# A change to a kernel

A Trainium2 kernel in raw Bass. Each change is traced through the code before it is run; then its result is given, and at the end why.

## The inputs

From the reference program:

~~~python
D_MODEL = 1024
BATCH = 1
SEQ = 2048
DEPTH = 1
N_META = 16
RWKV_WIDTH = D_MODEL // 2
HEAD_DIM = 64
RWKV_HEADS = RWKV_WIDTH // HEAD_DIM
W_LORA = 64
A_LORA = 64
G_LORA = 128
RWKV_PROJ = 3 * RWKV_WIDTH + W_LORA + A_LORA + G_LORA
RWKV_SPLITS = [RWKV_WIDTH, 2 * RWKV_WIDTH, 3 * RWKV_WIDTH, 3 * RWKV_WIDTH + W_LORA, 3 * RWKV_WIDTH + W_LORA + A_LORA]
GN_EPS = 64e-5
S5_WIDTH = D_MODEL // 2
S5_GROUP = 16
S5_GROUPS = S5_WIDTH // S5_GROUP
S5_STATE = 64
N_BRANCH = 2
PROJ_WIDTH = RWKV_PROJ + S5_WIDTH + N_BRANCH * D_MODEL
D_FF = 2816
CONV_W = 3
RMS_EPS = 1e-6
kernel_name = "rwkv7_s5_gated_hybrid_block"
~~~

The reference program's inputs, by name, type and shape:

~~~text
x: float32 [1, 2048, 1024]
meta_tokens: float32 [16, 1024]
norm_mix_pre: float32 [1, 1024]
norm_mix_post: float32 [1, 1024]
w_in: float32 [1, 1024, 4352]
rwkv_shift_mu: float32 [1, 1792]
rwkv_w0: float32 [1, 512]
rwkv_w_up: float32 [1, 64, 512]
rwkv_a0: float32 [1, 512]
rwkv_a_up: float32 [1, 64, 512]
rwkv_g_up: float32 [1, 128, 512]
rwkv_k_k: float32 [1, 512]
rwkv_k_a: float32 [1, 512]
rwkv_r_k: float32 [1, 8, 64]
rwkv_ln_gain: float32 [1, 512]
rwkv_ln_bias: float32 [1, 512]
rwkv_w_branch: float32 [1, 512, 1024]
s5_lambda_re: float32 [1, 32, 64]
s5_lambda_im: float32 [1, 32, 64]
s5_log_dt: float32 [1, 32]
s5_b_re: float32 [1, 32, 64, 16]
s5_b_im: float32 [1, 32, 64, 16]
s5_c_re: float32 [1, 32, 16, 64]
s5_c_im: float32 [1, 32, 16, 64]
s5_d: float32 [1, 512]
s5_w_glu: float32 [1, 512, 2048]
w_out: float32 [1, 1024, 1024]
norm_ffn_pre: float32 [1, 1024]
norm_ffn_post: float32 [1, 1024]
ffn_w_up: float32 [1, 1024, 5632]
ffn_conv_w: float32 [1, 3, 2816]
ffn_conv_b: float32 [1, 2816]
ffn_w_down: float32 [1, 2816, 1024]
~~~

## The kernel

This version passes the check below. Parts that the changes do not touch are left out, as marked.

~~~python
import math
from contextlib import ExitStack
import concourse.bass as bass
from concourse import mybir
F32 = mybir.dt.float32
F32R = mybir.dt.float32r
BF16 = mybir.dt.bfloat16
ALU = mybir.AluOpType
ACT = mybir.ActivationFunctionType
P = 128
D_MODEL, SEQ, N_META = 1024, 2048, 16
T = N_META + SEQ
KD = D_MODEL // P
SLOTS = 2
RMS_EPS, GN_EPS = 1e-6, 64e-5
RWKV_WIDTH, HEAD_DIM = D_MODEL // 2, 64
PAIRS = RWKV_WIDTH // P
# ... lines 18 to 35 left out
N_TOK = T // N_BLOCKS
COLUMNS = (("mu", M_RWKV), ("w0", PAIRS), ("a0", PAIRS), ("k_k", PAIRS), ("k_a", PAIRS), ("r_k", PAIRS), ("ln_g", PAIRS),
           ("ln_b", PAIRS), ("ffn_pre", KD), ("conv_w", CONV_W * M_FF), ("conv_b", M_FF))
COL = {name: sum(n for _, n in COLUMNS[:j]) for j, (name, _) in enumerate(COLUMNS)}
# ... lines 40 to 52 left out
    rows_loaded, gain_loaded, squares_done, std_ready, rstd_ready, unit_ready, turned, hi_ready, lo_ready, eps_ready = sems(
        name, [("rows_loaded", ROWS), "gain_loaded", "squares_done", "std_ready", "rstd_ready", "unit_ready", "turned",
               "hi_ready", "lo_ready", "eps_ready"])
    with ExitStack() as ctx:
        sb = lambda n, shape, dt: ctx.enter_context(nc.sbuf_tensor(f"{name}_{n}", shape, dt))
# ... lines 58 to 60 left out
        squares = sb("squares", [P, D_MODEL], BF16)
        stat = sb("stat", [P, ROWS, 3], F32)
        eps = sb("eps", [P, 1], F32)
        block = ctx.enter_context(nc.Block())
# ... lines 65 to 68 left out
        def _(sp):
            for t, at, n in TILES:
                if t >= ROWS:
                    sp.wait_ge(unit_ready, t - ROWS + 1)
                sp.dma_start(rows[0:n, t % ROWS, :], src[at:at + n, :]).then_inc(rows_loaded[t % ROWS], 16)
                if t == 0:
                    sp.dma_start(gains[:], gain_rows).then_inc(gain_loaded, 16)
# ... lines 76 to 119 left out
        def _(pe):
            for t, at, n in TILES:
                pe.wait_ge(unit_ready, t + 1)
                if t >= TURNS:
                    pe.wait_ge(lo_ready, t - TURNS + 1)
                for k in range(KD):
                    mm = nc.tensor.transpose(turned_ps(t, n)[:, k, :], unit[0:n, t % UNITS, k * P:(k + 1) * P], ident[0:n, 0:n])
                mm.then_inc(turned, 1)
# ... lines 128 to 133 left out
def in_projection(nc, name, sems, psum, x_hi, x_lo, w_tiles, mu, s5_small, s5_bc, s5_tab, s5_u, s5_y, rwkv_out, gate_out, ident):
# ... lines 135 to 145 left out
    G, H, C, N = S5_GROUPS, S5_GROUP, S5_CHUNK, S5_CHUNKS
# ... lines 147 to 151 left out
    with ExitStack() as ctx:
        sb = lambda n, shape, dt=F32: ctx.enter_context(nc.sbuf_tensor(f"{name}_{n}", shape, dt))
# ... lines 154 to 190 left out
        block = ctx.enter_context(nc.Block())
# ... lines 192 to 418 left out
        def _(dve):
# ... lines 420 to 537 left out
            def tables(k):
                gs = bass.ds(2 * k, TWO)
                mult, sub, add = ALU.mult, ALU.subtract, ALU.add
# ... lines 541 to 618 left out
            def tile(m, i, v, kind):
# ... lines 620 to 626 left out
                if kind == "rwkv":
# ... lines 628 to 633 left out
                    V.scalar_tensor_tensor(mixed[:, v, :], mixed[:, v, :], mu[:, bass.ds(r, 1)], pre[:, 2:2 + T],
                                           ALU.mult, ALU.add).then_inc(mixed_ready, 1)
# ... lines 636 to 644 left out
            tile_loop(dve, tile, scan_begins)
def rwkv_prepare(nc, name, sems, psum, proj, lora, cols, prep, bonus_out, gate_out, chunk_decay):
    (loaded, lora_loaded, lora_ready, constants_ready, zeroed, ones_ready,
# ... lines 648 to 664 stand in the diff
    WIDE = SPAN[0]
    with ExitStack() as ctx:
        sb = lambda n, shape, dt=F32: ctx.enter_context(nc.sbuf_tensor(f"{name}_{n}", shape, dt))
        ups = sb("ups", [P, 2, RWKV_WIDTH])
# ... lines 669 to 677 stand in the diff
        one_less = sb("one_less", [P, PAIRS])
        block = ctx.enter_context(nc.Block())
        col = lambda key, j: cols[:, COL[key] + j:COL[key] + j + 1]
# ... lines 681 to 685 left out
        blocks = lambda t: t.rearrange("p (n c) -> p n c", n=BLOCKS)
        ORDER = ("w", "a", "g", "bonus", "norm")
        banks_of = lambda which, s, n: banks((ORDER.index(which) + s) % 2, n)
        @block.sync
        def _(sp):
            tokens = lambda h: slice(START[h], START[h] + SPAN[h])
            def load(s, j, h, n):
                if s >= RKV_SLOTS:
                    sp.wait_ge(bonus_ready, s - RKV_SLOTS + 1)
                sp.dma_start(rkv[:, s % RKV_SLOTS, :, 0:n], proj[j:3 * PAIRS:PAIRS, :, tokens(h)].rearrange("a p t -> p a t")).then_inc(loaded[s % RKV_SLOTS], 16)
            sp.dma_start(ups[:], lora).then_inc(lora_loaded, 16)
            sp.dma_start(low[:], proj[3 * PAIRS:3 * PAIRS + 2].rearrange("a p t -> p a t")).then_inc(lora_loaded, 16)
# ... lines 698 to 705 stand in the diff
                sp.wait_ge(bonus_ready, s + 1)
                sp.dma_start(bonus_out[j][:, tokens(h)], bonus[:, h, 0:n]).then_inc(bonus_stored[h], 16)
                for unit in units(s + RKV_SLOTS, min(s + RKV_SLOTS + 1, UNITS)):
                    load(*unit)
            for h in range(2):
                for stored in (gate_stored, roles_stored, bonus_stored):
                    sp.wait_ge(stored[h], 16 * PAIRS)
        @block.tensor
# ... lines 714 to 751 left out
        def _(act):
# ... lines 753 to 755 left out
            def first_steps(s, j, h, n):
# ... lines 757 to 760 left out
                nc.scalar.activation(blocks(sig[:, h, 0:n]), banks_of("w", s, n), ACT.Sigmoid, bias=col("w0", j)).then_inc(sig_ready, 1)
                act.wait_ge(a_summed, s + 1)
                if s >= 2:
                    act.wait_ge(kk_a, s - 1)
                nc.scalar.activation(blocks(a[:, h, 0:n]), banks_of("a", s, n), ACT.Sigmoid, bias=col("a0", j)).then_inc(a_ready, 1)
# ... lines 766 to 775 stand in the diff
                nc.scalar.activation(work[:, h, 0:n], kk[:, h, 0:n], ACT.Square).then_inc(kk_squared, 1)
            for unit in units(0, 2):
                first_steps(*unit)
            for s, j, h, n in units():
# ... lines 780 to 783 left out
                nc.scalar.activation(sig[:, h, 0:n], cs[:, h, 0:n], ACT.Exp, scale=-DECAY).then_inc(decay_exp, 1)
                nc.scalar.activation(cs_prev[:, h, 0:n], cs_prev[:, h, 0:n], ACT.Exp, scale=-DECAY).then_inc(prev_exp, 1)
                act.wait_ge(decay_exp, s + 1)
                nc.scalar.activation(cs[:, h, 0:n], cs[:, h, 0:n], ACT.Exp, scale=DECAY).then_inc(grow_exp, 1)
# ... lines 788 to 794 left out
        def _(dve):
# ... lines 796 to 826 left out
            for s, j, h, n in units():
                r, v = rkv[:, s % RKV_SLOTS, 0, 0:n], rkv[:, s % RKV_SLOTS, 2, 0:n]
                kk_, work_, a_, bonus_ = kk[:, h, 0:n], work[:, h, 0:n], a[:, h, 0:n], bonus[:, h, 0:n]
# ... lines 830 to 839 left out
                V.tensor_tensor(role[:, h, ROLE_K, 0:n], bonus_, cs[:, h, 0:n], ALU.mult).then_inc(role_k, 1)
                dve.wait_ge(norm_inverted, s + 1)
                V.tensor_tensor(kk_, kk_, work_, ALU.mult).then_inc(kk_normed, 1)
                dve.wait_ge(kk_normed, s + 1)
                dve.wait_ge(prev_exp, s + 1)
                V.scalar_tensor_tensor(role[:, h, ROLE_A, 0:n], kk_, -1.0, cs_prev[:, h, 0:n], ALU.mult, ALU.mult).then_inc(role_a, 1)
                V.tensor_tensor(kk_, kk_, a_, ALU.mult).then_inc(kk_a, 1)
                dve.wait_ge(kk_a, s + 1)
                V.tensor_tensor(role[:, h, ROLE_B, 0:n], kk_, cs[:, h, 0:n], ALU.mult).then_inc(role_b, 1)
                for unit in units(s + 2, min(s + 3, UNITS)):
                    dve.wait_ge(role_b, s + 1)
# ... lines 851 to 873 stand in the diff
        heads_ar = sb("heads_ar", [P, 4, 2, PAIRS, 2, S])
        heads_bkv = sb("heads_bkv", [P, LANES, 3, PAIRS, 2, S])
        grams = sb("grams", [P, 4, 3, PAIRS, P])
        toks = sb("toks", [P, 4, 3, PAIRS, P])
        pairs_ar = sb("pairs_ar", [P, LANES, PAIRS, 2, S])
        l_t = sb("l_t", [P, LANES, PAIRS, P])
        x = sb("x", [P, LANES, PAIRS, P])
        q = sb("q", [P, LANES, PAIRS, P])
# ... lines 882 to 887 left out
        y_bd = sb("y_bd", [P, PAIRS, 2, HEAD_DIM])
        stat = sb("stat", [P, 4, PAIRS])
        eps = sb("eps", [P, 1])
        flat = sb("flat", [P, 2, PAIRS, LANES * S])
        post = sb("post", [P, 2, 2, PAIRS, LANES * S])
        block = ctx.enter_context(nc.Block())
        LEVELS, FIRST_LEVELS = 5, 3
        WIDE = LANES * S
# ... lines 896 to 899 left out
        MASKED = 9
        LX, XQ = (0, 2), (1, 3)
# ... lines 902 to 907 stand in the diff
            if not isinstance(c, int) or c > 0:
                eng.wait_ge(sem, per * c)
        def seen(g, lane):
            return g - 1 if lane == 0 else g
        def chunk_of(g, lane):
            return 2 * g - 1 if lane == 0 else 2 * g
        def first(c):
            return isinstance(c, int) and c == 0
        def groups(eng, step):
            step(0, 0, 0, (1,), BOTH)
            with eng.Fori(0, (GROUPS - 3) // 2) as i:
                step(2 * i + 1, 1, i, BOTH, BOTH)
                step(2 * i + 2, 0, i + 1, BOTH, BOTH)
            step(GROUPS - 2, 1, (GROUPS - 3) // 2, BOTH, BOTH)
            step(GROUPS - 1, 0, (GROUPS - 1) // 2, BOTH, ())
        @block.sync
        def _(sp):
# ... lines 925 to 931 left out
            def load_pre(g, lane):
# ... lines 933 to 936 left out
                for q, r in enumerate((ROLE_A, ROLE_R)):
                    sp.dma_start(pairs_ar[:, lane, :, q, S - n:S], prep[r][:, :, bass.ds(t0, n)].rearrange("j p t -> p j t")).then_inc(pre_loaded[lane], 16)
                for q, src in enumerate((prep[ROLE_B], prep[ROLE_K], v_dram)):
                    load(heads_bkv[:, lane, q], src, t0, n, pre_loaded[lane])
            def load_main(g, parity, lane):
                c, v = chunk_of(g, lane), slot(parity, lane)
                t0, n = tokens_of(c)
                again = not isinstance(g, int) or c >= 4
                if again:
                    sp.wait_ge(w_done, c - 3)
                load(heads_ar[:, v, 0], prep[ROLE_A], t0, n, a_loaded[v])
                if again:
                    sp.wait_ge(y_done, c - 3)
                load(heads_ar[:, v, 1], prep[ROLE_R], t0, n, r_loaded[v])
# ... lines 951 to 981 stand in the diff
            T_ = nc.tensor
            pre_role = lambda lane, r, j: heads_bkv[:, lane, {ROLE_B: 0, ROLE_K: 1, ROLE_V: 2}[r], j].rearrange("p h c -> p (h c)")
            main_role = lambda v, r, j: heads_ar[:, v, {ROLE_A: 0, ROLE_R: 1}[r], j].rearrange("p h c -> p (h c)")
            def grams_of(lane, v, k):
                at(pe, pre_loaded[lane], 128, k, 128)
# ... lines 987 to 1002 left out
            def lx(lane, v, k, l):
# ... lines 1004 to 1011 left out
            def xq(lane, v, k, l, last):
# ... lines 1013 to 1023 left out
            def turn_x(lane, v, k, l):
# ... lines 1025 to 1028 left out
            def main_w(g, parity, lane, loads, pairs):
                c, v, k = chunk_of(g, lane), slot(parity, lane), seen(g, lane)
                if pairs[0] == 0:
                    before = loads - 1 if v == slot(0, 0) else loads
                    pe.wait_ge(a_loaded[v], 32 * before + 32)
                    at(pe, toks_ready[lane], 3, k, 3)
                    at(pe, toks_ready[1], 3, seen(g, 1), 3)
                    at(pe, masked[lane], MASKED, k, MASKED)
                    at(pe, m_ready, 1, c, 1)
                    done(pe, w_ready, 1, c)
                for j in pairs:
                    T_.matmul(bank(4)[:, j, :], grams[:, v, 0, j, :], toks[:, v, V_PLACE, j, :], start=True, stop=False)
                    mm = T_.matmul(bank(4)[:, j, :], main_role(v, ROLE_A, j), m[:, (lane + 1) % 2, j, :], start=False, stop=True)
                if pairs[-1] == PAIRS - 1:
                    mm.then_inc(w_done, 1)
            def main_u(g, parity, lane):
                c, v, k = chunk_of(g, lane), slot(parity, lane), seen(g, lane)
                at(pe, x_ready[lane], LEVELS, k, LEVELS)
                at(pe, w_ready, 1, c, 1)
                done(pe, u_ready, 1, c)
                for j in range(PAIRS):
                    mm = T_.matmul(bank(5)[:, j, :], x_t[:, v, j, :], w[:, j, :], start=True, stop=True)
                mm.then_inc(u_done, 1)
            def main_m(g, parity, lane, pairs):
                c, v = chunk_of(g, lane), slot(parity, lane)
                if pairs[0] == 0:
                    at(pe, u_ready, 1, c, 1)
                    done(pe, m_half, 1, c)
                    done(pe, y_flat, 2, c)
                for j in pairs:
                    T_.matmul(bank(6)[:, j, :], toks[:, v, K_PLACE, j, :], toks[:, v, V_PLACE, j, :], start=True, stop=False)
                    mm = T_.matmul(bank(6)[:, j, :], toks[:, v, B_PLACE, j, :], u[:, j, :], start=False, stop=True)
                if pairs[-1] == PAIRS - 1:
                    mm.then_inc(m_done, 1)
# ... lines 1063 to 1075 left out
            def turn_y(c, states):
                at(pe, normed, 2, c, 2)
                pe.wait_ge(m_half, states)
                at(pe, y_flat, 2, c, 2)
                for j in range(PAIRS):
                    mm = T_.transpose(bank(6)[:, j, :], y_bd[:, j].rearrange("p h c -> p (h c)"), ident)
                mm.then_inc(y_turned, 1)
# ... lines 1083 to 1119 left out
            def step(g, parity, loads, mains, pres):
                n, o = g + 1, 1 - parity
                has_a = 0 in mains
                b = chunk_of(g, 1)
                pb = b - 2
                has_pb = not isinstance(g, int) or g >= 1
                two, four = ((0, 1), (2, 3)), (0, 1, 2, 3)
                next_loads = loads + 1 if parity == 1 else loads
                ys = lambda lane, pairs: main_y(g, parity, lane, loads, pairs)
                ws = lambda lane, pairs: main_w(g, parity, lane, loads, pairs)
                if not pres:
                    main_u(g, parity, 0)
                    main_m(g, parity, 0, four)
                    ys(0, four)
                    turn_y(pb, b)
                    ws(1, four)
                    main_u(g, parity, 1)
                    ys(1, four)
                    turn_y(b - 1, b)
                    turn_y(b, b)
                    return
                place = pre_head(n, o, pres, (lambda: main_u(g, parity, 0)) if has_a else lambda: None,
                                 (lambda: main_m(g, parity, 0, four)) if has_a else lambda: None)
# ... lines 1143 to 1174 stand in the diff
            pe.wait_ge(masks_loaded, 16)
            levels(pre_head(0, 0, (1,)), lambda l, chain: None, FIRST_LEVELS)
            for sem, n in ((lx_done, FIRST_LEVELS), (xq_done, FIRST_LEVELS), (xt_turned, FIRST_LEVELS - 1)):
                pe.wait_ge(sem[1], n)
                pe.sem_inc(sem[1], LEVELS - FIRST_LEVELS)
            groups(pe, step)
        @block.vector
# ... lines 1182 to 1206 stand in the diff
                    V.tensor_tensor(dst[rows, :, h * S:(h + 1) * S], bank(b)[rows, :, q * S:(q + 1) * S],
                                    masks[rows, mk, h * S:(h + 1) * S].unsqueeze(1).broadcast_to([64, PAIRS, S]), ALU.mult).then_inc(masked[lane], 1)
            def masks_first(n, parity, lane):
                k, v = seen(n, lane), slot(parity, lane)
                at(dve, grams_done[lane], 2, k, 1)
                c = chunk_of(n, lane)
                if not isinstance(n, int) or c >= 4:
# ... lines 1214 to 1229 left out
            def updates(n, parity, lanes, l, last=LEVELS - 1):
                for lane in lanes:
                    at(dve, xq_done[lane], LEVELS, seen(n, lane), l + 1)
                    dst = x[:, lane] if l < last else x_t[:, slot(parity, lane)]
                    V.tensor_tensor(dst, dst, bank(XQ[lane]), ALU.add).then_inc(x_ready[lane], 1)
# ... lines 1235 to 1242 left out
            def norm_mean(c):
                at(dve, y_ready, 2, c, 2)
                V.tensor_reduce(stat[:, 0, :], y[:], mybir.AxisListType.X, ALU.add).then_inc(norm_own, 1)
                at(dve, norm_own, OWN, c, 1)
                V.tensor_scalar(stat[:, 0, :], stat[:, 0, :], 1.0 / HEAD_DIM, None, ALU.mult).then_inc(norm_own, 1)
                at(dve, norm_own, OWN, c, 2)
                V.tensor_tensor(y[:], y[:], wide_stat(0), ALU.subtract).then_inc(norm_own, 1)
            def norm_squares(c):
                at(dve, sq_ready, 1, c, 1)
                V.tensor_reduce(stat[:, 1, :], y_sq[:], mybir.AxisListType.X, ALU.add).then_inc(norm_own, 1)
            def norm_divide(c):
                at(dve, std_done, 1, c, 1)
                V.reciprocal(stat[:, 3, :], stat[:, 2, :]).then_inc(norm_own, 1)
                at(dve, norm_own, OWN, c, 5)
                done(dve, y_turned, 1, c)
# ... lines 1258 to 1276 stand in the diff
                has_pb = not isinstance(g, int) or g >= 1
                if not pres:
                    state(a, 1)
                    for c in (b - 2, a, b):
# ... lines 1281 to 1291 stand in the diff
                if has_a:
# ... lines 1293 to 1325 stand in the diff
            groups(dve, step)
        @block.scalar
        def _(act):
            A = nc.scalar
            A.preload_act_table(ACT.Sqrt)
            act.sem_inc(y_flat, 2)
            act.sem_inc(lo_ready, 2)
            def toks_out(n, parity, lane):
                k, v = seen(n, lane), slot(parity, lane)
                for t, (_, place) in enumerate(TOKS):
                    at(act, toks_done[lane], 3, k, t + 1)
                    A.activation(toks[:, v, place], bank(TOK_BANKS[lane][t]), ACT.Copy).then_inc(toks_ready[lane], 1)
# ... lines 1338 to 1340 left out
            def turned_x(n, parity, lanes, l):
                for lane in lanes:
                    at(act, xt_turned[lane], LEVELS - 1, seen(n, lane), l + 1)
                    A.activation(x_t[:, slot(parity, lane)], bank(LX[lane]), ACT.Copy).then_inc(xt_ready[lane], 1)
            def w_out(c):
                at(act, w_done, 1, c, 1)
                done(act, u_done, 1, c)
                A.activation(w[:], bank(4), ACT.Copy).then_inc(w_ready, 1)
            def u_out(c):
                at(act, u_done, 1, c, 1)
                done(act, y_done, 1, c)
                A.activation(u[:], bank(5), ACT.Copy).then_inc(u_ready, 1)
            def y_out_of(c):
                at(act, y_done, 1, c, 1)
                done(act, normed, 2, c)
                for h in range(2):
                    rows = slice(h * 64, (h + 1) * 64)
                    A.activation(y[rows], bank(7)[rows, :, h * 64:(h + 1) * 64], ACT.Copy).then_inc(y_ready, 1)
            def squares(c):
                at(act, norm_own, 5, c, 3)
                A.activation(y_sq[:], y[:], ACT.Square).then_inc(sq_ready, 1)
            def deviation(c):
                at(act, norm_own, 5, c, 4)
                A.activation(stat[:, 2, :], stat[:, 1, :], ACT.Sqrt, scale=1.0 / HEAD_DIM, bias=eps[:]).then_inc(std_done, 1)
            def y_flat_out(g, parity, lane):
                c = chunk_of(g, lane)
                at(act, y_turned, 1, c, 1)
                act.wait_ge(lo_ready, g + 1)
# ... lines 1369 to 1376 stand in the diff
                has_a = 0 in mains
                a, b = chunk_of(g, 0), chunk_of(g, 1)
                pb = b - 2
                has_pb = not isinstance(g, int) or g >= 1
                if not pres:
                    u_out(a)
# ... lines 1383 to 1401 stand in the diff
                    toks_out(n, o, lane)
# ... lines 1403 to 1428 stand in the diff
            x1_out(0, 1)
            for l in range(FIRST_LEVELS - 1):
# ... lines 1431 to 1438 stand in the diff
            ("act_loaded", 2), "act_split_hi", "act_split_lo", "weight_loaded", "split_hi", "split_lo", "a_done", "glu_done", "a_mixed", "sig_ready", "za_used",
            "term_ready", "mixed_ready", "gate_a_loaded", ("gate_b_loaded", 2), ("stored", 2)])
    with ExitStack() as ctx:
        sb = lambda n, shape, dt: ctx.enter_context(nc.sbuf_tensor(f"{name}_{n}", shape, dt))
        y_hi = sb("y_hi", [P, K4, T], F32R)
        y_lo = sb("y_lo", [P, K4, T], F32R)
# ... lines 1445 to 1449 left out
        gate = sb("gate", [P, 2, T], F32)
# ... lines 1451 to 1453 left out
        block = ctx.enter_context(nc.Block())
# ... lines 1455 to 1470 left out
        def _(sp):
# ... lines 1472 to 1480 left out
            def load_gate_b(m, h):
                cols = slice(h * (T // 2), (h + 1) * (T // 2))
# ... lines 1483 to 1516 left out
        def _(pe):
# ... lines 1518 to 1524 left out
            def tile(m, i, u):
                pe.wait_ge(split_hi, m + 1)
                pe.wait_ge(split_lo, m + 1)
                for n in range(N_BLOCKS):
                    pe.wait_ge(a_mixed, m * N_BLOCKS + n + N_BLOCKS - A_BANKS + 1)
                    cols = slice(a_first + n * N_TOK, a_first + (n + 1) * N_TOK)
                    product(psum[:, a_bank(n), 0:N_TOK], u, 0,
                            lambda k: ((w_hi, ya_hi[:, k, cols]), (w_hi, ya_lo[:, k, cols]), (w_lo, ya_hi[:, k, cols]))).then_inc(a_done, 1)
                for n in range(N_BLOCKS):
                    cols = slice(n * N_TOK, (n + 1) * N_TOK)
# ... lines 1535 to 1572 left out
        def _(dve):
# ... lines 1574 to 1586 left out
            def tile(m, i, u):
                dve.wait_ge(stored[u], 16 * i + 16)
                dve.wait_ge(gate_a_loaded, 16 * m + 16)
                for n in range(N_BLOCKS):
                    if isinstance(m, int) and m == 0 and n < 3:
                        split_activations(n)
                    cols = slice(n * N_TOK, (n + 1) * N_TOK)
# ... lines 1594 to 1596 left out
                for n in range(N_BLOCKS):
                    cols = slice(n * N_TOK, (n + 1) * N_TOK)
# ... lines 1599 to 1613 left out
def token_projection(nc, name, sems, psum, acts, first_col, w_dram, k_tiles, passes, gain, residual, out, out_first, meta_tile, next_norm=None):
# ... lines 1615 to 1619 left out
    weight_loaded, w_hi_done, w_lo_done, k_done, acts_loaded, acts_hi, acts_lo, evacuated, rows_loaded, summed, \
        squares_done, std_ready, rstd_ready, scaled, finished, stored, gain_loaded, eps_ready = sems(name, [
# ... lines 1622 to 1627 left out
        sb = lambda n, shape, dt: ctx.enter_context(nc.sbuf_tensor(f"{name}_{n}", shape, dt))
# ... lines 1629 to 1635 left out
        squares = sb("squares", [P, D_MODEL], BF16)
        stat = sb("stat", [P, SLOTS, 3], F32)
        eps = sb("eps", [P, 1], F32)
# ... lines 1639 to 1645 left out
        block = ctx.enter_context(nc.Block())
# ... lines 1647 to 1652 left out
            def step(i, u):
                after = args(i + u, 1 - u)
                if ahead and after:
                    ahead(*after)
                if body:
                    body(*args(i, u))
# ... lines 1659 to 1845 left out
def ffn_up(nc, name, sems, psum, x, x_hi, x_lo, w_tiles, conv_w, conv_b, hidden_out):
# ... lines 1847 to 1849 left out
    with ExitStack() as ctx:
        sb = lambda n, shape, dt: ctx.enter_context(nc.sbuf_tensor(f"{name}_{n}", shape, dt))
# ... lines 1852 to 1856 left out
        block = ctx.enter_context(nc.Block())
# ... lines 1858 to 1869 left out
        def _(sp):
            def load(m):
                sp.wait_ge(split_lo, m + 1)
                sp.dma_start(weight[:], w_tiles[bass.ds(m, 1)].rearrange("o p a k c -> p (o a k) c")).then_inc(weight_loaded, 16)
            def store(m, u):
                sp.wait_ge(b_used, m * N_BLOCKS + 2 * N_BLOCKS)
                sp.dma_start(hidden_out[bass.ds(m, 1)].rearrange("o p t -> p (o t)"), hidden[:, u, :]).then_inc(stored[u], 16)
            for u in range(SLOTS):
                sp.sem_inc(stored[u], 16)
            for u in range(SLOTS):
                load(u)
            with sp.Fori(1, M_FF // 2) as i:
                for u in range(SLOTS):
                    load(2 * i + u)
                    store(2 * i - 2 + u, u)
            for u in range(SLOTS):
                store(2 * LAST + u, u)
            for u in range(SLOTS):
                sp.wait_ge(stored[u], 16 * M_FF // 2 + 16)
# ... lines 1889 to 1938 left out
        def _(dve):
# ... lines 1940 to 1954 left out
            def tile(m, i, u):
# ... lines 1956 to 1967 left out
                for n in range(N_BLOCKS):
                    skip = N_META if n == 0 else 0
                    cols = hidden[:, u, n * N_TOK - N_META + skip:(n + 1) * N_TOK - N_META]
# ... lines 1971 to 1973 left out
def hybrid_block(nc, ins, out):
    dram = lambda name, shape: nc.dram_tensor("scratch_" + name, shape, F32).ap()
    rwkv_proj = dram("rwkv_proj", [M_RWKV, P, T])
    gates = dram("gates", [M_GATE, P, T])
    s5_u = dram("s5_u", [P, S5_GROUPS, S5_CHUNKS])
    roles = dram("roles", [4, PAIRS, P, T])
    bonus = dram("bonus", [PAIRS, P, T])
    rwkv_gate = dram("rwkv_gate", [PAIRS, P, T])
# ... lines 1982 to 1986 left out
    with ExitStack() as ctx:
        in_use = []
        def sems(prefix, names):
            def new(n):
                in_use.append(nc.alloc_semaphore(f"{prefix}_{n}"))
                return in_use[-1]
            return [new(n) if isinstance(n, str) else [new(f"{n[0]}{j}") for j in range(n[1])] for n in names]
# ... lines 1994 to 1997 left out
        psum = ctx.enter_context(nc.psum_tensor("psum", [P, 8, 512], F32))
        cols_t = ctx.enter_context(nc.sbuf_tensor("cols_sb", [P, N_COLS], F32))
        ident_t = ctx.enter_context(nc.sbuf_tensor("ident_sb", [P, P], F32))
        decay_t = ctx.enter_context(nc.sbuf_tensor("chunk_decay", [P, PAIRS, CHUNKS], F32))
        cols, ident, decay = cols_t[:], ident_t[:], decay_t[:]
        consts_loaded, = sems("main", ["consts_loaded"])
        with nc.Block() as block:
            @block.sync
            def _(sp):
                sp.dma_start(cols, ins["columns"]).then_inc(consts_loaded, 16)
                sp.dma_start(ident, ins["identity"]).then_inc(consts_loaded, 16)
                sp.wait_ge(consts_loaded, 32)
        def normed_part(name, stack):
            return stack.enter_context(nc.sbuf_tensor(name, [P, KD, T], F32R))
        with ExitStack() as inner:
            x_hi, x_lo = normed_part("x_hi", inner), normed_part("x_lo", inner)
            norm_transpose(nc, "pre", sems, psum, ins["h0"], ins["mix_pre"], x_hi, x_lo, ident)
            in_projection(nc, "proj", sems, psum, x_hi, x_lo, ins["w_in_tiles"], cols[:, COL["mu"]:COL["mu"] + M_RWKV],
                          ins["s5_small"], ins["s5_bc"], s5_tab, s5_u, s5_y, rwkv_proj, gates, ident)
        stage_ends()
        rwkv_prepare(nc, "prep", sems, psum, rwkv_proj, ins["lora"], cols, roles, bonus, rwkv_gate, decay)
# ... lines 2019 to 2025 stand in the diff
            h_normed = inner.enter_context(nc.sbuf_tensor("h_normed", [P, KD, T], F32))[:]
            token_projection(nc, "mixout", sems, psum, mixed, N_META, ins["w_out"], KD, 1, ins["mix_post"], ins["h0"], h1, N_META, True,
                             (h_normed, cols[:, COL["ffn_pre"]:COL["ffn_pre"] + KD], ident))
            stage_ends()
        with ExitStack() as inner:
            h_lo, h_hi = normed_part("h_lo", inner), normed_part("h_hi", inner)
            ffn_up(nc, "up", sems, psum, h_normed, h_hi, h_lo, ins["w_up_tiles"], cols[:, COL["conv_w"]:COL["conv_w"] + CONV_W * M_FF],
                   cols[:, COL["conv_b"]:COL["conv_b"] + M_FF], hidden)
        token_projection(nc, "down", sems, psum, hidden, 0, ins["w_down"], M_FF // 2, 2, ins["ffn_post"], h1, out, 0, False)
# ... lines 2035 to 2078 left out
def kernel(**inputs):
# ... lines 2080 to 2084 left out
    ins = {name: nc.dram_tensor(f"in_{name}", a.shape, F32, kind="ExternalInput").ap() for name, a in arrays.items()}
# ... lines 2086 to 2089 left out
~~~

## The check

Each version is built for the chip and then run in the instruction-level simulator with its race detector on. The run must end, and the outputs must be finite and agree with the reference within bounds. A version can fail by a data race, a semaphore race, a deadlock, NaN or inf, wrong values, a read of memory that it has not written, or a refusal by the build. The simulator fills memory that was never written with NaN and refuses most reads of bytes that still belong to an earlier tile.

## Change 1, to the kernel above

~~~diff
--- before.py
+++ after.py
@@ -648,17 +648,17 @@
      w_summed, a_summed, g_summed, norm_summed, bonus_summed,
      sig_ready, a_ready, gate_ready, kk_squared, prev_exp, decay_exp, grow_exp, chunk_copied, norm_log,
      kk_scaled, scanned, prev_ready, factor_ready, key_ready, role_k, role_r, norm_capped, norm_inverted, kk_normed,
-     role_a, kk_a, role_b, rk_ready, bonus_raw, bonus_ready, scaled_ready, roles_stored, bonus_stored, gate_stored) = sems(name, [
+     role_a, kk_a, role_b, rk_ready, bonus_ready, roles_stored, bonus_stored, gate_stored) = sems(name, [
          ("loaded", 3), "lora_loaded", "lora_ready", "constants_ready", "zeroed", "ones_ready",
          "w_summed", "a_summed", "g_summed", "norm_summed", "bonus_summed",
          "sig_ready", "a_ready", "gate_ready", "kk_squared", "prev_exp", "decay_exp", "grow_exp", "chunk_copied", "norm_log",
          "kk_scaled", "scanned", "prev_ready", "factor_ready", "key_ready", "role_k", "role_r", "norm_capped", "norm_inverted",
-         "kk_normed", "role_a", "kk_a", "role_b", "rk_ready", "bonus_raw", "bonus_ready", "scaled_ready", ("roles_stored", 2), ("bonus_stored", 2),
+         "kk_normed", "role_a", "kk_a", "role_b", "rk_ready", "bonus_ready", ("roles_stored", 2), ("bonus_stored", 2),
          ("gate_stored", 2)])
     DECAY = math.exp(-0.5)
     UNITS = 2 * PAIRS
     BLOCKS = 4
-    RKV_SLOTS, GATE_SLOTS = 3, 3
+    RKV_SLOTS = 3
     FIRST = (CHUNKS + 1) // 2
     SPAN = (N_META + (FIRST - 1) * CHUNK, T - N_META - (FIRST - 1) * CHUNK)
     START = (0, SPAN[0])
@@ -669,9 +669,8 @@
         low = sb("low", [P, 2, T])
         rkv = sb("rkv", [P, RKV_SLOTS, 3, WIDE])
         sig, a, cs, cs_prev, kk, work, bonus = (sb(n, [P, 2, WIDE]) for n in ("sig", "a", "cs", "cs_prev", "kk", "work", "bonus"))
-        gate = sb("gate", [P, GATE_SLOTS, WIDE])
+        gate = sb("gate", [P, 2, WIDE])
         rk = sb("rk", [P, 2, WIDE])
-        scaled = sb("scaled", [P, 2, WIDE])
         role = sb("role", [P, 2, 4, WIDE])
         mask = sb("mask", [P, T])
         heads = sb("heads", [P, P])
@@ -698,8 +697,8 @@
             for unit in units(0, RKV_SLOTS):
                 load(*unit)
             for s, j, h, n in units():
-                sp.wait_ge(scaled_ready, s + 1)
-                sp.dma_start(gate_out[j][:, tokens(h)], scaled[:, h, 0:n]).then_inc(gate_stored[h], 16)
+                sp.wait_ge(gate_ready, s + 1)
+                sp.dma_start(gate_out[j][:, tokens(h)], gate[:, h, 0:n]).then_inc(gate_stored[h], 16)
                 for ready in (role_k, role_r, role_a, role_b):
                     sp.wait_ge(ready, s + 1)
                 sp.dma_start(prep[:, j, :, tokens(h)].rearrange("r p t -> p r t"), role[:, h, :, 0:n]).then_inc(roles_stored[h], 16)
@@ -766,10 +765,7 @@
                 act.wait_ge(g_summed, s + 1)
                 if s >= 2:
                     act.wait_ge(gate_stored[h], 16 * (s // 2))
-                nc.scalar.activation(blocks(scaled[:, h, 0:n]), banks_of("g", s, n), ACT.Copy, scale=col("ln_g", j)).then_inc(scaled_ready, 1)
-                if s >= GATE_SLOTS:
-                    act.wait_ge(bonus_ready, s - GATE_SLOTS + 1)
-                nc.scalar.activation(blocks(gate[:, s % GATE_SLOTS, 0:n]), banks_of("g", s, n), ACT.Copy).then_inc(gate_ready, 1)
+                nc.scalar.activation(blocks(gate[:, h, 0:n]), banks_of("g", s, n), ACT.Copy).then_inc(gate_ready, 1)
                 act.wait_ge(kk_scaled, s + 1)
                 if s >= 2:
                     act.wait_ge(kk_normed, s - 1)
@@ -851,23 +847,20 @@
                     scale_kk(*unit)
                 dve.wait_ge(bonus_summed, s + 1)
                 dve.wait_ge(role_k, s + 1)
-                V.tensor_tensor(blocks(bonus_), banks_of("bonus", s, n), blocks(v), ALU.mult).then_inc(bonus_raw, 1)
-                dve.wait_ge(bonus_raw, s + 1)
-                dve.wait_ge(gate_ready, s + 1)
-                V.scalar_tensor_tensor(bonus_, bonus_, col("ln_b", j), gate[:, s % GATE_SLOTS, 0:n], ALU.add, ALU.mult).then_inc(bonus_ready, 1)
-def rwkv_chunks(nc, name, sems, psum, prep, v_dram, chunk_decay, masks_dram, bonus_dram, gate_dram, y_hi, y_lo, ident):
+                V.tensor_tensor(blocks(bonus_), banks_of("bonus", s, n), blocks(v), ALU.mult).then_inc(bonus_ready, 1)
+def rwkv_chunks(nc, name, sems, psum, prep, v_dram, chunk_decay, masks_dram, bonus_dram, gate_dram, cols, y_hi, y_lo, ident):
     NC_, S = CHUNKS, CHUNK
     LANES = 2
     GROUPS = (NC_ + 1) // LANES
-    (masks_loaded, pre_loaded, a_loaded, r_loaded, cleared, grams_cleared, eps_set) = sems(name, [
-        "masks_loaded", ("pre_loaded", LANES), ("a_loaded", 4), ("r_loaded", 4), "cleared", "grams_cleared", "eps_set"])
+    (masks_loaded, pre_loaded, a_loaded, r_loaded, cleared, bkv_cleared, main_cleared, late_cleared, grams_cleared, eps_set) = sems(name, [
+        "masks_loaded", ("pre_loaded", LANES), ("a_loaded", 4), ("r_loaded", 4), "cleared", "bkv_cleared", "main_cleared", "late_cleared", "grams_cleared", "eps_set"])
     (grams_done, masked, q_init, toks_done, toks_ready, x1_turned, x1_ready, lx_done, q_ready, xq_done, x_ready, xt_turned, xt_ready) = sems(name + "_pre", [
         ("grams_done", LANES), ("masked", LANES), ("q_init", LANES), ("toks_done", LANES), ("toks_ready", LANES), ("x1_turned", LANES), ("x1_ready", LANES),
         ("lx_done", LANES), ("q_ready", LANES), ("xq_done", LANES), ("x_ready", LANES), ("xt_turned", LANES), ("xt_ready", LANES)])
     (w_done, w_ready, u_done, u_ready, m_done, m_half, m_ready, y_done, y_ready, norm_own, sq_ready, std_done, normed, y_turned, y_flat,
-     post_loaded, scaled, shifted, hi_ready, lo_ready) = sems(name + "_main", [
+     post_loaded, affine_ready, shifted, scaled, hi_ready, lo_ready) = sems(name + "_main", [
         "w_done", "w_ready", "u_done", "u_ready", "m_done", "m_half", "m_ready", "y_done", "y_ready", "norm_own", "sq_ready", "std_done", "normed",
-        "y_turned", "y_flat", ("post_loaded", 2), "scaled", "shifted", "hi_ready", "lo_ready"])
+        "y_turned", "y_flat", ("post_loaded", 2), "affine_ready", "shifted", "scaled", "hi_ready", "lo_ready"])
     with ExitStack() as ctx:
         sb = lambda n, shape, dt=F32: ctx.enter_context(nc.sbuf_tensor(f"{name}_{n}", shape, dt))
         masks = sb("masks", [P, 8, P])
@@ -902,6 +895,7 @@
         wide = lambda mk: masks[:, mk, :].unsqueeze(1).broadcast_to([P, PAIRS, P])
         bank = lambda b: psum[:, b, :].rearrange("p (j c) -> p j c", j=PAIRS)
         slot = lambda parity, lane: 2 * parity + lane
+        col = lambda key, j: cols[:, COL[key] + j:COL[key] + j + 1]
         def at(eng, sem, per, c, n):
             eng.wait_ge(sem, per * c + n)
         def done(eng, sem, per, c):
@@ -951,31 +945,33 @@
             def load_post(g, parity):
                 t0, n = (0, N_META) if isinstance(g, int) and g == 0 else (g * WIDE + (N_META - WIDE), WIDE)
                 if not isinstance(g, int) or g >= 2:
-                    sp.wait_ge(shifted, g - 1)
+                    sp.wait_ge(scaled, g - 1)
                 for q, src in enumerate((gate_dram, bonus_dram)):
                     sp.dma_start(post[:, parity, q, :, WIDE - n:WIDE], src[:, :, bass.ds(t0, n)].rearrange("j p t -> p j t")).then_inc(post_loaded[parity], 16)
-            sp.wait_ge(cleared, 2)
+            sp.wait_ge(cleared, 1)
+            sp.wait_ge(bkv_cleared, 1)
             load_pre(0, 1)
-            sp.wait_ge(cleared, 6)
-            load_main(0, 0, 1)
+            sp.wait_ge(bkv_cleared, 2)
             load_pre(1, 0)
             load_pre(1, 1)
-            sp.wait_ge(cleared, 8)
-            load_post(0, 0)
+            sp.wait_ge(main_cleared, 1)
+            load_main(0, 0, 1)
+            sp.wait_ge(late_cleared, 4)
             for lane in BOTH:
                 load_main(1, 1, lane)
-            load_post(1, 1)
+            load_post(0, 0)
             load_pre(2, 0)
             load_pre(2, 1)
             for lane in BOTH:
                 load_main(2, 0, lane)
+            load_post(1, 1)
             with sp.Fori(0, (GROUPS - 3) // 2) as i:
                 for at_group, parity in ((2 * i + 2, 0), (2 * i + 3, 1)):
-                    load_post(at_group, parity)
                     for lane in BOTH:
                         load_pre(at_group + 1, lane)
                     for lane in BOTH:
                         load_main(at_group + 1, 1 - parity, lane)
+                    load_post(at_group, parity)
             load_post(GROUPS - 1, 0)
         @block.tensor
         def _(pe):
@@ -1143,32 +1139,37 @@
                 def fill(l, chain):
                     if l == 0:
                         if chain is lx and has_a:
-                            ys(0, two[0])
+                            ys(0, (0, 1))
                         if chain is xq and has_a:
-                            ys(0, two[1])
-                        if chain is turn_x:
-                            ws(1, two[0])
+                            ys(0, (2,))
+                        if chain is turn_x and has_a:
+                            ys(0, (3,))
                     if l == 1:
                         if chain is lx:
-                            ws(1, two[1])
-                        if chain is xq and has_pb:
-                            turn_y(pb, b)
+                            ws(1, (0,))
+                        if chain is xq:
+                            ws(1, (1, 2))
                         if chain is turn_x:
-                            main_u(g, parity, 1)
+                            ws(1, (3,))
+                            if has_pb:
+                                turn_y(pb, b)
                     if l == 2:
                         if chain is lx:
+                            main_u(g, parity, 1)
+                        if chain is xq:
                             main_m(g, parity, 1, two[0])
+                        if chain is turn_x:
+                            main_m(g, parity, 1, two[1])
+                    if l == 3:
                         if chain is xq:
-                            main_m(g, parity, 1, two[1])
+                            ys(1, (0,))
                         if chain is turn_x:
-                            ys(1, (0,))
-                    if l == 3:
-                        ys(1, ({lx: 1, xq: 2, turn_x: 3}[chain],))
+                            ys(1, (1,))
                     if l == 4:
                         if chain is lx:
-                            main_w(n, o, 0, next_loads, two[0])
+                            ys(1, (2, 3))
                         if chain is xq:
-                            main_w(n, o, 0, next_loads, two[1])
+                            main_w(n, o, 0, next_loads, four)
                         if chain is turn_x and has_a:
                             turn_y(b - 1, b + 1)
                 levels(place, fill)
@@ -1182,25 +1183,11 @@
         def _(dve):
             V = nc.vector
             V.memset(pairs_ar[:, 1].rearrange("p b c d -> p (b c d)"), 0.0).then_inc(cleared, 1)
-            V.memset(heads_bkv[:, 1].rearrange("p b c d e -> p (b c d e)"), 0.0).then_inc(cleared, 1)
-            V.memset(heads_ar[:, 1].rearrange("p b c d e -> p (b c d e)"), 0.0).then_inc(cleared, 1)
-            V.memset(heads_bkv[:, 0].rearrange("p b c d e -> p (b c d e)"), 0.0).then_inc(cleared, 1)
             V.memset(l_t[:].rearrange("p a b c -> p (a b c)"), 0.0).then_inc(grams_cleared, 1)
             V.memset(grams[:, 1].rearrange("p b c d -> p (b c d)"), 0.0).then_inc(grams_cleared, 1)
-            V.memset(post[:, 0].rearrange("p b c d -> p (b c d)"), 0.0).then_inc(cleared, 1)
-            V.memset(flat[:, 0].rearrange("p c d -> p (c d)"), 0.0).then_inc(cleared, 1)
+            V.memset(eps[:], GN_EPS).then_inc(eps_set, 1)
             dve.wait_ge(grams_cleared, 2)
             dve.wait_ge(masks_loaded, 16)
-            def clear_rest():
-                V.memset(m[:], 0.0).then_inc(m_ready, 1)
-                V.memset(eps[:], GN_EPS).then_inc(eps_set, 1)
-                V.memset(y_bd[:], 0.0).then_inc(eps_set, 1)
-                V.memset(heads_ar[:, 2:4].rearrange("p a b c d e -> p (a b c d e)"), 0.0).then_inc(cleared, 1)
-                V.memset(heads_ar[:, 0].rearrange("p b c d e -> p (b c d e)"), 0.0).then_inc(cleared, 1)
-                for v in (2, 3, 0):
-                    V.memset(grams[:, v].rearrange("p b c d -> p (b c d)"), 0.0).then_inc(grams_cleared, 1)
-                dve.wait_ge(eps_set, 2)
-                dve.wait_ge(grams_cleared, 5)
             def mask_product(lane, dst, b, q, mk):
                 for h in range(2):
                     rows = slice(h * 64, (h + 1) * 64)
@@ -1258,19 +1245,7 @@
                 for h in range(2):
                     rows = slice(h * 64, (h + 1) * 64)
                     V.tensor_tensor(y_bd[rows, :, h, :], y[rows], wide_stat(3)[rows], ALU.mult).then_inc(normed, 1)
-            def gained(g, parity, loads):
-                chunks = 2 * g + 1
-                dve.wait_ge(y_flat, 2 * chunks + 2)
-                dve.wait_ge(post_loaded[parity], 32 * loads + 32)
-                V.tensor_tensor(flat[:, parity], flat[:, parity], post[:, parity, 0], ALU.mult).then_inc(scaled, 1)
-                dve.wait_ge(scaled, g + 1)
-                V.tensor_tensor(flat[:, parity], flat[:, parity], post[:, parity, 1], ALU.add).then_inc(shifted, 1)
-            def low_part(g, parity):
-                dve.wait_ge(hi_ready, g + 1)
-                at_cols = bass.ds(g * WIDE, WIDE)
-                V.tensor_tensor(y_lo[:, :, at_cols], flat[:, parity], y_hi[:, :, at_cols].bitcast(F32), ALU.subtract).then_inc(lo_ready, 1)
             def step(g, parity, loads, mains, pres):
-                last_loads = loads if parity == 1 else loads - 1
                 n, o = g + 1, 1 - parity
                 has_a = 0 in mains
                 a, b = chunk_of(g, 0), chunk_of(g, 1)
@@ -1281,11 +1256,9 @@
                         norm_mean(c)
                         norm_squares(c)
                         norm_divide(c)
-                        if c != a:
-                            q, s_ = (g - 1, o) if c != b else (g, parity)
-                            gained(q, s_, last_loads if c != b else loads)
-                            low_part(q, s_)
                     return
+                if has_pb:
+                    norm_mean(b - 2)
                 masks_first(n, o, 0)
                 masks_first(n, o, 1)
                 masks_rest(n, o, 0)
@@ -1293,33 +1266,27 @@
                     state(a, 1)
                 masks_rest(n, o, 1)
                 if has_pb:
-                    norm_mean(b - 2)
+                    norm_squares(b - 2)
                 for l in range(LEVELS):
                     products(n, pres, l)
+                    updates(n, o, pres, l)
                     if l == 0 and has_pb:
-                        norm_squares(b - 2)
-                    if l == 1 and has_pb:
                         norm_divide(b - 2)
+                    if l == 1 and has_a:
+                        norm_mean(a)
                     if l == 2 and has_a:
-                        norm_mean(a)
-                    if l == 3 and has_pb:
-                        gained(g - 1, o, last_loads)
+                        norm_squares(a)
                     if l == 3:
                         state(b, 0)
                         if has_a:
-                            norm_squares(a)
-                    if l == 4 and has_a:
-                        norm_divide(a)
-                    updates(n, o, pres, l)
-                    if l == 4 and has_pb:
-                        low_part(g - 1, o)
+                            norm_divide(a)
             masks_first(0, 0, 1)
             masks_rest(0, 0, 1)
             for l in range(FIRST_LEVELS):
                 products(0, (1,), l)
                 updates(0, 0, (1,), l, FIRST_LEVELS - 1)
-                if l == 0:
-                    clear_rest()
+            dve.wait_ge(late_cleared, 5)
+            dve.wait_ge(grams_cleared, 5)
             for sem in (q_ready, x_ready):
                 dve.wait_ge(sem[1], FIRST_LEVELS)
                 dve.sem_inc(sem[1], LEVELS - FIRST_LEVELS)
@@ -1369,8 +1336,13 @@
                 for h in range(2):
                     rows = slice(h * 64, (h + 1) * 64)
                     A.activation(flat[rows, parity, :, lane * S:(lane + 1) * S], bank(6)[rows, :, h * 64:(h + 1) * 64], ACT.Copy).then_inc(y_flat, 1)
+            def affine(g, parity):
+                chunks = 2 * g + 1
+                act.wait_ge(y_flat, 2 * chunks + 2)
+                for j in range(PAIRS):
+                    A.activation(flat[:, parity, j], flat[:, parity, j], ACT.Identity, bias=col("ln_b", j), scale=col("ln_g", j)).then_inc(affine_ready, 1)
             def high_part(g, parity):
-                act.wait_ge(shifted, g + 1)
+                act.wait_ge(scaled, g + 1)
                 A.activation(y_hi[:, :, bass.ds(g * WIDE, WIDE)], flat[:, parity], ACT.Copy).then_inc(hi_ready, 1)
             def step(g, parity, loads, mains, pres):
                 n, o = g + 1, 1 - parity
@@ -1383,19 +1355,23 @@
                     squares(pb)
                     deviation(pb)
                     y_out_of(a)
+                    w_out(b)
                     y_flat_out(g - 1, o, 1)
-                    high_part(g - 1, o)
-                    w_out(b)
                     squares(a)
                     deviation(a)
                     u_out(b)
+                    affine(g - 1, o)
                     y_out_of(b)
                     y_flat_out(g, parity, 0)
                     squares(b)
                     deviation(b)
+                    high_part(g - 1, o)
                     y_flat_out(g, parity, 1)
+                    affine(g, parity)
                     high_part(g, parity)
                     return
+                if has_pb:
+                    squares(pb)
                 if has_a:
                     u_out(a)
                 for lane in pres:
@@ -1403,26 +1379,27 @@
                 for lane in pres:
                     x1_out(n, lane)
                 if has_pb:
-                    squares(pb)
+                    deviation(pb)
                 turned_x(n, o, pres, 0)
-                if has_pb:
-                    deviation(pb)
+                if has_a:
+                    y_out_of(a)
+                turned_x(n, o, pres, 1)
                 w_out(b)
-                turned_x(n, o, pres, 1)
-                u_out(b)
                 if has_pb:
                     y_flat_out(g - 1, o, 1)
-                if has_a:
-                    y_out_of(a)
-                turned_x(n, o, pres, 2)
+                u_out(b)
                 if has_a:
                     squares(a)
+                turned_x(n, o, pres, 2)
+                if has_pb:
+                    affine(g - 1, o)
+                if has_a:
                     deviation(a)
                 turned_x(n, o, pres, 3)
+                y_out_of(b)
+                w_out(chunk_of(n, 0))
                 if has_pb:
                     high_part(g - 1, o)
-                w_out(chunk_of(n, 0))
-                y_out_of(b)
                 if has_a:
                     y_flat_out(g, parity, 0)
             toks_out(0, 0, 1)
@@ -1431,8 +1408,38 @@
                 turned_x(0, 0, (1,), l)
             act.wait_ge(xt_ready[1], FIRST_LEVELS - 1)
             act.sem_inc(xt_ready[1], LEVELS - FIRST_LEVELS)
-            act.wait_ge(eps_set, 2)
+            act.wait_ge(eps_set, 1)
             groups(act, step)
+        @block.gpsimd
+        def _(pool):
+            G = nc.gpsimd
+            G.memset(heads_bkv[:, 1].rearrange("p b c d e -> p (b c d e)"), 0.0).then_inc(bkv_cleared, 1)
+            G.memset(heads_bkv[:, 0].rearrange("p b c d e -> p (b c d e)"), 0.0).then_inc(bkv_cleared, 1)
+            G.memset(heads_ar[:, 1].rearrange("p b c d e -> p (b c d e)"), 0.0).then_inc(main_cleared, 1)
+            G.memset(m[:], 0.0).then_inc(m_ready, 1)
+            for v in (2, 3, 0):
+                G.memset(grams[:, v].rearrange("p b c d -> p (b c d)"), 0.0).then_inc(grams_cleared, 1)
+            G.memset(heads_ar[:, 2:4].rearrange("p a b c d e -> p (a b c d e)"), 0.0).then_inc(late_cleared, 1)
+            G.memset(heads_ar[:, 0].rearrange("p b c d e -> p (b c d e)"), 0.0).then_inc(late_cleared, 1)
+            G.memset(post[:, 0].rearrange("p b c d -> p (b c d)"), 0.0).then_inc(late_cleared, 1)
+            G.memset(flat[:, 0].rearrange("p c d -> p (c d)"), 0.0).then_inc(late_cleared, 1)
+            G.memset(y_bd[:], 0.0).then_inc(late_cleared, 1)
+            pool.wait_ge(late_cleared, 5)
+            def gained(g, parity, loads):
+                pool.wait_ge(affine_ready, PAIRS * g + PAIRS)
+                pool.wait_ge(post_loaded[parity], 32 * loads + 32)
+                G.tensor_tensor(flat[:, parity], flat[:, parity], post[:, parity, 1], ALU.add).then_inc(shifted, 1)
+                pool.wait_ge(shifted, g + 1)
+                G.tensor_tensor(flat[:, parity], flat[:, parity], post[:, parity, 0], ALU.mult).then_inc(scaled, 1)
+                pool.wait_ge(hi_ready, g + 1)
+                at_cols = bass.ds(g * WIDE, WIDE)
+                G.tensor_tensor(y_lo[:, :, at_cols], flat[:, parity], y_hi[:, :, at_cols].bitcast(F32), ALU.subtract).then_inc(lo_ready, 1)
+            def step(g, parity, loads, mains, pres):
+                if not isinstance(g, int) or g >= 1:
+                    gained(g - 1, 1 - parity, loads if parity == 1 else loads - 1)
+                if not pres:
+                    gained(g, parity, loads)
+            groups(pool, step)
 def branch_mix(nc, name, sems, psum, ya_hi, ya_lo, a_first, yb_dram, w_tiles, gates, mix_out):
     act_loaded, act_split_hi, act_split_lo, weight_loaded, split_hi, split_lo, a_done, glu_done, a_mixed, sig_ready, za_used, \
         term_ready, mixed_ready, gate_a_loaded, gate_b_loaded, stored = sems(name, [
@@ -2019,7 +2026,7 @@
         with ExitStack() as inner:
             before = 2 * CHUNK - N_META
             y_hi, y_lo = (inner.enter_context(nc.sbuf_tensor(n, [P, PAIRS, before + T], F32R)) for n in ("rwkv_y_hi", "rwkv_y_lo"))
-            rwkv_chunks(nc, "chunk", sems, psum, roles, rwkv_proj[2 * PAIRS:3 * PAIRS], decay, ins["chunk_masks"], bonus, rwkv_gate, y_hi, y_lo, ident)
+            rwkv_chunks(nc, "chunk", sems, psum, roles, rwkv_proj[2 * PAIRS:3 * PAIRS], decay, ins["chunk_masks"], bonus, rwkv_gate, cols, y_hi, y_lo, ident)
             stage_ends()
             branch_mix(nc, "mix", sems, psum, y_hi, y_lo, before, s5_y, ins["w_mix_tiles"], gates, mixed)
         with ExitStack() as inner:
~~~

### Trace

1. The hunks in order.
 - `rwkv_prepare` semaphores: `bonus_raw` and `scaled_ready` go, and `GATE_SLOTS` goes.
 - Buffers: `gate` becomes `[P, 2, WIDE]`, and `scaled` goes.
 - SP stores `gate[:, h]` on `gate_ready`.
 - ACT makes one copy of bank "g" instead of two.
 - DVE ends the bonus at `bonus * v`.
 - `rwkv_chunks`: new `cols` argument; new `bkv_cleared`, `main_cleared`, `late_cleared`, `affine_ready`; new helper `col`.
 - SP: waits split by clear, `load_post` moved later and gated on `scaled`.
 - PE `fill`: `ys`, `ws`, `main_u` move between levels, `turn_y` and `main_m` within one (banks 4 to 7).
 - DVE: most memsets, `gained` and `low_part` go; the norm steps move.
 - ACT: `affine` added, the order changed, `eps_set` wait is 1.
 - New gpsimd block: memsets, add, multiply, low part.
 - The call passes `cols`.

2. Arithmetic. The old result is `y*ln_g*gate + (bonus + ln_b)*gate`. The new one is `((y*ln_g + ln_b) + bonus)*gate`. The two are equal. The group 0, lane 0 half of `flat` is zero, becomes `ln_b`, then is multiplied by the zeroed part of `post[:, 0, 0]`. That closes it.

3. The prepare stage: can `gate[:, h]` be overwritten before its store? Unit s=2 (h=0) waits `gate_stored[0] >= 16`, the store of s=0; s=7 (h=1) waits 48, three stores. Stores of one h are separated by that wait, so counts do not mix. `bonus_ready` now follows the only read of `v`, so the `rkv` reload is still ordered. PE's reuse of bank "g" is in omitted lines.

4. Clears against SP loads. `load_pre(0, 1)` needs `pairs_ar[:, 1]` (`cleared` 1, DVE) and `heads_bkv[:, 1]` (`bkv_cleared` 1, Pool). Lane 0 needs `bkv_cleared` 2. `load_main(0, 0, 1)` needs `main_cleared` 1. `late_cleared` counts `heads_ar[2:4]`, `heads_ar[0]`, `post[0]`, `flat[0]`, `y_bd`; SP waits 4, which covers the three buffers it loads. Each of these semaphores has one incrementing engine. `m_ready` gets 1 from Pool and later increments from DVE. Does this mix? `main_w(0)` waits `m_ready >= 1`, and DVE's state for chunk 0 follows that chunk's matmuls, hence the Pool increment. Ordered.

5. `flat` and `y_bd` are cleared by Pool and later written by ACT and DVE. DVE does `dve.wait_ge(late_cleared, 5)` before `groups`; its `normed` leads to PE `y_turned` and then ACT `y_flat_out`. Closed. `eps` is set by DVE, `eps_set` is 1, and ACT waits 1 before `deviation`.

6. `grams_cleared` is now incremented by two engines. DVE:
 `V.memset(l_t...).then_inc(grams_cleared, 1)`, `V.memset(grams[:, 1]...).then_inc(grams_cleared, 1)`, then `dve.wait_ge(grams_cleared, 2)`. Pool: `for v in (2, 3, 0): G.memset(grams[:, v]...).then_inc(grams_cleared, 1)`.
 What orders the three Pool increments after DVE's wait for 2? Pool has no wait before them; its first is `pool.wait_ge(late_cleared, 5)`, which comes later and is on its own memsets. So DVE's wait can be met by `l_t` plus `grams[:, 2]`, or by `grams[:, 2]` and `grams[:, 3]`, while the memset of `grams[:, 1]` is unfinished.

7. Does another wait cover it? The next line is `dve.wait_ge(masks_loaded, 16)`, an SP load, which says nothing of DVE's memsets. `masks_first(0, 0, 1)` waits `grams_done[1]`, produced by PE from `pre_loaded[1]`. SP issues that load after `cleared` 1 and `bkv_cleared` 1. `cleared` is incremented by the `pairs_ar` memset, ahead of `l_t` and `grams[:, 1]`. No visible wait names the two guarded memsets. The mask products then write the triangle blocks those memsets zero. The Trainium skill says that the DRAIN does not make a same-engine read after write safe; on a write after write, as here, it is silent, so DVE queue order is not shown to replace the wait. By likely timing Pool reaches `grams[:, 2]` after four other memsets, so data would probably be right, but the meaning of count 2 is not fixed. The later wait for 5 is sound, since all five increments are needed.

8. Pool's steady counts. Group 0: `affine_ready >= 4`; `post_loaded[0] >= 32`. Middle g=2i+1: `gained(2i, 0, i)` waits `32*i + 32`. At g=2i+2 with loads i+1, `gained(2i+1, 1, i)` waits `32*i + 32`. The last step does GROUPS-2 with loads-1 and GROUPS-1 with loads. All match. `shifted` orders add and multiply, and `hi_ready` orders `y_hi` before the low part. `lo_ready` starts at 2 from ACT; Pool's increments follow `affine_ready`, hence ACT's. Operands are SBUF only, legal for GpSimd.

9. `affine(g-1)` waits `2*(2(g-1)+1)+2 = 4g`. The start value 2 plus two per chunk 0 to 2g-2 gives 4g. Right. `load_post(g)` waits `scaled >= g-1`, so group g-2 has read both halves.

10. Deadlock through the later `load_post`? At i=0 SP issues pre 3 and main 3 before post 2. Main 3 needs `y_done >= 3`, chunk 2, in step 1. ACT in step 1 needs only post 0 for `high_part(0)`, already loaded. Step 2 needs post 1, loaded before the loop. The shape repeats for i.

11. PE, ACT and DVE order in a middle step. PE `turn_y(pb, b)` at level 1 needs `m_half` b, from `state(a, 1)` before the levels, and `normed` of pb, from `norm_divide(b-2)` at level 0. `main_m(b)` at level 2 needs `y_flat` 2b; ACT's `y_flat_out(g-1, o, 1)` comes before `u_out(b)`. `y_out_of(a)` waits `normed` of pb, level 0. `y_out_of(b)` waits `normed` of a, DVE level 3, whose deviation precedes `turned_x(3)`. `w_out(chunk_of(n, 0))` follows PE level 4. No cycle. In the last step PE does `turn_y(pb, b)` before `ws(1)`; ACT's `w_out(b)` needs both, and neither waits on a later ACT item.

12. Weighing. Counts, bank hand-overs and values hold. The fault is step 6: two engines increment `grams_cleared` with nothing ordering them, and DVE waits for an intermediate value that different sets of increments satisfy. It holds on every schedule as a property of the code and is met at the start of the chunk stage. Possible overwriting of `grams[:, 1]` is its consequence and ranks below. The forecast is a report of a semaphore race; the remaining doubt is that the usual timing gives the right values.

Verdict before the run: it fails with a semaphore race (chance of passing: 17 in 100).

### Result

The version failed with a semaphore race.

~~~text
SemaphoreRace: DVE (I-7300) waits for semaphore $158 chunk_grams_cleared >= 2, which can be met by DVE (I-7295) (incremented it to 1), DVE (I-7296) (incremented it to 2) and also by Pool (I-8429) (incremented it to 3), Pool (I-8430) (incremented it to 4), Pool (I-8431) (incremented it to 5): on hardware the wait may pass after either.
~~~

## Trying a fix

Step 6 found this. The wait for `grams_cleared` >= 2 is I-7300; DVE's I-7295 and I-7296 are the `l_t` and `grams[:, 1]` memsets, and Pool's I-8429 to I-8431 are the loop over `(2, 3, 0)`. Pool's three need a separately counted semaphore.

~~~diff
--- before.py
+++ after.py
@@ -1287,5 +1287,5 @@
                 updates(0, 0, (1,), l, FIRST_LEVELS - 1)
             dve.wait_ge(late_cleared, 5)
-            dve.wait_ge(grams_cleared, 5)
+            dve.wait_ge(main_cleared, 4)
             for sem in (q_ready, x_ready):
                 dve.wait_ge(sem[1], FIRST_LEVELS)
@@ -1419,5 +1419,5 @@
             G.memset(m[:], 0.0).then_inc(m_ready, 1)
             for v in (2, 3, 0):
-                G.memset(grams[:, v].rearrange("p b c d -> p (b c d)"), 0.0).then_inc(grams_cleared, 1)
+                G.memset(grams[:, v].rearrange("p b c d -> p (b c d)"), 0.0).then_inc(main_cleared, 1)
             G.memset(heads_ar[:, 2:4].rearrange("p a b c d e -> p (a b c d e)"), 0.0).then_inc(late_cleared, 1)
             G.memset(heads_ar[:, 0].rearrange("p b c d e -> p (b c d e)"), 0.0).then_inc(late_cleared, 1)
~~~

`grams_cleared` now has only DVE's two increments, so its wait for 2 needs both. `main_cleared` is incremented by Pool alone: the first is `heads_ar[:, 1]`, which SP awaits, and DVE's wait for 4 takes in the three `grams` memsets. SP's wait for 1 rests on Pool's increments arriving in order, as `bkv_cleared` already does. No semaphore is added. The remaining risk is a second fault in the moved steps or in left-out lines. Chance of passing: 85 in 100.

The patched version passed the check.

The pass confirms that the message is gone and that no second fault stands behind it in the simulator; the patched version was not run on a chip. The patch cures the fault and gives up no part of the change: DVE still awaits the three `grams` memsets, and its wait for 4 adds only `heads_ar[:, 1]`, which Pool issues before them. "Pool's three need a separately counted semaphore" is too strong: Pool could instead wait until DVE's wait for 2 has passed.

## Why change 1 failed

The deciding rule is how the checker treats a wait for at least a count: an increment that it did not count is safe when ordered after the wait, or after the increments that the wait counted. Pool's three were ordered after neither.

Before the change all five increments were DVE's, the last three issued by `clear_rest()` after the wait for 2.

On a chip the wait could lose its meaning. Damage would also need Pool to finish its four earlier memsets and at least one `grams` memset while a DVE memset is unfinished. No printed wait rules this out, and likely timing makes it rare. Not run, so harm is unclear.

The trace in hindsight. Step 6 decided it, and it holds. The result settles the doubt in step 12, whether the usual order of increments would hide the race: the checker reports it although DVE reached 1 and 2 first. The overwriting of `grams[:, 1]` feared in step 7 was not shown by any run. Step 3 left PE's reuse of bank "g" open, and step 11 rested partly on left-out lines such as `state`; the patched version, which keeps both parts, showed no fault there.

To carry over. When memsets move to another engine but keep their semaphore, list every engine that increments it and check each wait for an intermediate count. Such a wait is safe with the other engine's increments ordered after it or after the increments it counts, or with a semaphore of its own.
